# A change to a kernel

A Trainium2 kernel in raw Bass. Each change is traced through the code before it is run; then its result is given, and at the end why.

## The inputs

From the reference program:

~~~python
D_MODEL = 2048
BATCH = 1
SEQ = 256
DEPTH = 1
MIX_WIDTH = D_MODEL
RWKV_WIDTH = MIX_WIDTH // 2
RWKV_HEAD = 64
RWKV_HEADS = RWKV_WIDTH // RWKV_HEAD
DECAY_LORA = 64
AAA_LORA = 64
GATE_LORA = 160
RWKV_LN_EPS = 64e-5
ATT_WIDTH = MIX_WIDTH - RWKV_WIDTH
ATT_HEAD = 128
ATT_HEADS = ATT_WIDTH // ATT_HEAD
ATT_KV_HEADS = 2
IDX_HEADS = 16
IDX_HEAD = 64
TOPK_MAX = 256
Q_BLOCK = 128
ROPE_THETA = 500000.0
N_MEM = 256
CROSS_HEADS = 4
CROSS_HEAD = 128
D_FF = 4 * D_MODEL
NORM_EPS = 1e-5
RWKV_SPLITS = (RWKV_WIDTH, RWKV_WIDTH, RWKV_WIDTH, DECAY_LORA, AAA_LORA, GATE_LORA)
ATT_SPLITS = (ATT_WIDTH, ATT_KV_HEADS * ATT_HEAD, ATT_KV_HEADS * ATT_HEAD,
              IDX_HEADS * IDX_HEAD, IDX_HEAD, IDX_HEADS)
RWKV_COLS = sum(RWKV_SPLITS)
ATT_COLS = sum(ATT_SPLITS)
IN_COLS = RWKV_COLS + ATT_COLS
CHUNK = 64
N_META = 16
HEAD_DIM = 128
SB_HEADS = 8
FOX_HEADS = 8
SB_WIDTH = SB_HEADS * HEAD_DIM
FOX_WIDTH = FOX_HEADS * HEAD_DIM
MIX_WIDTH_2 = SB_WIDTH + FOX_WIDTH
def setup_inputs(seed=0):
    out = dict(first_inputs(seed))
    for name, value in second_inputs(seed + 1).items():
        if name != "x":
            out[name + "_2"] = value
    return out
def setup_inputs(seed=0):
    import zlib
    import numpy as np
    out = dict(_drawn_inputs(seed))
    spreads = {}
    factors = {'lnx_w': 3.428,
     'lnx_b': 3.432,
     'norm_cross': 7.908,
     'norm_mem': 5.568,
     'fox_q_gain_2': 5.643,
     'fox_k_gain_2': 6.148,
     'sb_out_gain_2': 8.11,
     'fox_out_gain_2': 13.262,
     'norm_ffn_2': 7.985}
    for name, (base, spread) in spreads.items():
        noise = np.random.default_rng([zlib.crc32(name.encode()), seed]).standard_normal(out[name].shape)
        drawn = base * np.exp(spread * noise) if base else spread * noise
        out[name] = jnp.asarray(drawn.astype(out[name].dtype))
    for name, factor in factors.items():
        out[name] = (out[name] * factor).astype(out[name].dtype)
    return out
~~~

## The kernel

This version passes the check below. Parts that the changes do not touch are left out, as marked.

~~~python
import numpy as np
import concourse.bass as bass
from concourse import mybir
from concourse.alu_op_type import AluOpType as ALU
from contextlib import ExitStack
FP32 = mybir.dt.float32
I32 = mybir.dt.int32
U32 = mybir.dt.uint32
FP32R = mybir.dt.float32r
ACT = mybir.ActivationFunctionType
AX = mybir.AxisListType.X
P = 128
D = 2048
SEQ = 256
TILES = SEQ // P
# ... lines 16 to 19 left out
R_W, R_HEAD = 1024, 64
R_HEADS = R_W // R_HEAD
# ... lines 22 to 43 left out
CHUNK = 512
# ... lines 45 to 86 left out
def build(nc, A, out):
    with ExitStack() as ctx:
# ... lines 89 to 98 left out
        with nc.sbuf_tensor("lasting", [P, BASE], FP32) as lasting, nc.sbuf_tensor("zone", [P, TOTAL - BASE], FP32) as zone_all:
            pass
        parts, place = {}, 0
        for name, off, n in (("w_hi", RING, PARTS * CHUNK), ("w_lo", RING + PARTS * CHUNK, PARTS * CHUNK),
# ... lines 103 to 105 left out
            if off > place:
                ctx.enter_context(nc.sbuf_tensor(f"space_{place}", [P, off - place], FP32))
            if n:
                parts[off] = ctx.enter_context(nc.sbuf_tensor(name, [P, n], FP32R))
            place = off + n
        ints = ctx.enter_context(nc.sbuf_tensor("ints", [P, 32], I32))
        acc = ctx.enter_context(nc.psum_tensor("acc", [P, 8, CHUNK], FP32))
        top = [0]
        def at(off, *shape):
            n = 1
            for s in shape:
                n *= s
            assert off + n <= TOTAL, (off, n)
            v = zone_all[:, off - BASE:off - BASE + n] if off >= BASE else lasting[:, off:off + n]
            assert off >= BASE or off + n <= BASE
            if len(shape) == 2:
                v = v.rearrange("p (a b) -> p a b", a=shape[0])
            if len(shape) == 3:
                v = v.rearrange("p (a b c) -> p a b c", a=shape[0], b=shape[1])
            return v
# ... lines 126 to 139 left out
        ident = take(P)
        tri = take(P)
        upper = take(P)
        upper16 = take(P)
        lower16 = take(P)
        lower_rest = take(P)
        halves = take(8)[:, 0:2]
# ... lines 147 to 150 left out
        small = take(552)
# ... lines 152 to 156 left out
        bank = lambda k: acc[:, k, :]
        ssum, var, rstd = small[:, 0:4], small[:, 4:8], small[:, 8:12]
        rmax, rsum, rinv = small[:, 12:20], small[:, 20:28], small[:, 28:36]
        invf = small[:, 36:52]
        posf = small[:, 52:54]
# ... lines 162 to 168 stand in the diff
        ang = small[:, 302:334].rearrange("p (t j) -> p t j", t=TILES)
        turns_i = ints[:, 0:32].rearrange("p (t j) -> p t j", t=TILES)
        zero_row = small[:, 334:335]
        yst = small[:, 424:488].rearrange("p (k t h) -> p k t h", k=2, t=TILES)
        kss = yst[:, 0]
        turn_tmp = small[:, 488:552].rearrange("p (k t j) -> p k t j", k=2, t=TILES)
# ... lines 175 to 186 left out
        key_t = at(z, TILES, R_W); z += TILES * R_W
        beta_t = at(z, TILES, R_W); z += TILES * R_W
        gate = at(z, TILES, R_W); z += TILES * R_W
        zs = z
        logd = at(z, R_W); z += R_W
        params = at(z, 4, R_W); z += 4 * R_W
        kk_sq = at(z, R_W)
        w0 = gate[:, 1]
# ... lines 195 to 207 stand in the diff
        qT = at(z, TILES, A_HEADS, P); z += SEQ * A_HEADS
        score = at(z, TILES, SEQ); z += TILES * SEQ
        left = at(z, SEQ); z += SEQ
# ... lines 211 to 214 left out
        cqT = at(Z + 2 * TILES * R_W, C_HEADS, SEQ)
        co = at(Z + 2 * TILES * R_W + C_HEADS * SEQ, TILES, C_W)
# ... lines 217 to 286 left out
        spots = [n * D for n in range(4)] + [base + (3 + n) * D for n in range(4)] + [X0 + n * D for n in range(4)]
# ... lines 288 to 347 left out
                     (64, 16, "norm_mix_2"), (80, 8, "sb_out_gain_2"), (88, 8, "fox_out_gain_2"), (96, 16, "norm_ffn_2"),
                     (112, 1, "fox_q_gain_2"), (113, 1, "fox_k_gain_2")]
        BIAS_ROW = 114
# ... lines 351 to 357 stand in the diff
            n = stage_no[name]
            inside = n if who == 0 else sum(s[who] for s in STAGES[:n])
            whole = len(STAGES) if who == 0 else sum(s[who] for s in STAGES)
            return (pair * whole + inside) * 2 + u + 1
        def g_wait(eng, pair, name, u, who):
# ... lines 363 to 371 stand in the diff
            else:
                with eng.Fori(0, n) as i:
                    body(i)
# ... lines 375 to 403 left out
        def _(sp):
            def stream(g):
                rows = g.w.rearrange("(s p) n -> p s n", p=P)
                def body(i):
                    for c in range(g.per_body):
                        width = g.widths[c]
                        for j in range(g.tiles):
# ... lines 411 to 413 left out
                            cols = bass.ds(i * (g.per_body * CHUNK) + g.col0 + c * CHUNK, width)
# ... lines 415 to 421 left out
            for row, rows, name in GAIN_ROWS:
                sp.dma_start(gain_rows[row:row + rows], A[name][0].rearrange("(s p) -> s p", p=P)).then_inc(s_gain, 16)
# ... lines 424 to 437 left out
        def _(pool):
# ... lines 439 to 446 left out
            def rests(*names):
                for name in names:
                    g = G[name]
                    def body(i):
                        for c in range(g.per_body):
                            width = g.widths[c]
                            for s in range(g.slabs):
                                slot, k = g.tile(i, c, s // SLOT_SLABS)[0], s % PARTS
                                pool.wait_ge(hi_ready, g.slab(i, c, s) + 1)
                                pool.tensor_tensor(w_lo[:, k, 0:width], ring[:, slot, s % SLOT_SLABS, 0:width],
                                                   w_hi[:, k, 0:width].bitcast(FP32), ALU.subtract).then_inc(lo_ready, 1)
# ... lines 458 to 469 left out
            step(pool.tensor_tensor(lower_rest, lower_rest, lower16, ALU.subtract))
            step(pool.memset(halves, 1.0))
            keep(halves, [[-64, 2]], 0, 1)
            keep(halves, [[64, 2]], 63, -1)
            for m, off in ((causal, 0), (strict, -1)):
                step(pool.memset(m, 0.0))
                for t in range(TILES):
# ... lines 477 to 482 stand in the diff
            def head_sums(dst, x, tmp):
                part, n = heads(tmp), R_HEAD // 2
                while n > 1:
                    step(TT(part[:, :, 0:n], x[:, :, 0:n], x[:, :, n:2 * n], ALU.add))
                    x, n = part, n // 2
                return TT(dst, part[:, :, 0], part[:, :, 1], ALU.add)
# ... lines 489 to 498 left out
            for t in range(TILES):
                for col, heads_n, width, half, stride in ((Q0, A_HEADS + A_KV, A_HEAD, 16, 1), (QI0, I_HEADS + 1, I_HEAD, 8, 2)):
# ... lines 501 to 508 left out
                    TT(x1, r[0], r[1], ALU.subtract)
                    step(TT(x2, r[2], r[3], ALU.add))
                step(pool.tensor_scalar(p[:, t, WI0:WI0 + I_HEADS], p[:, t, WI0:WI0 + I_HEADS], (I_HEADS * I_HEAD) ** -0.5, None, ALU.mult))
# ... lines 512 to 518 stand in the diff
                y = key_t[:, t]
                step(head_sums(yst[:, 0, t], heads(y), y_sq))
                step(pool.tensor_scalar(yst[:, 0, t], yst[:, 0, t], 1.0 / R_HEAD, None, ALU.mult))
# ... lines 522 to 524 left out
                pool.tensor_scalar(yst[:, 1, t], yst[:, 1, t], 1.0 / R_HEAD, 64e-5, ALU.mult, ALU.add).then_inc(s_yv, 1)
# ... lines 526 to 557 left out
        def _(act):
            step = Chain(act, s_act)
            def norm_start(name, src, rows=P, xn=xn):
                act.activation(xn[0:rows, 0], src(0), ACT.Square, accum_out=ssum[0:rows, 0:1]).then_inc(s_ss, 1)
            def norm_finish(name, src, rows=P, xn=xn):
                tiles = norm_tiles[name]
                act.wait_ge(s_var, norm_no[name] + 1)
                act.activation(rstd[0:rows, 0:tiles], var[0:rows, 0:tiles], ACT.Sqrt).then_inc(s_sd, 1)
                act.wait_ge(s_rstd, norm_no[name] + 1)
                if name != "final":
                    act.activation(xn[0:rows, 0], src(0), ACT.Copy, scale=var[0:rows, 0:1]).then_inc(s_xn, 1)
# ... lines 569 to 571 left out
            def hi(g, i, c, s, width=None):
                width = width or g.widths[min(c, len(g.widths) - 1)]
# ... lines 574 to 577 left out
                act.activation(w_hi[:, s % PARTS, 0:width], ring[:, slot, s % SLOT_SLABS, 0:width], ACT.Copy).then_inc(hi_ready, 1)
# ... lines 579 to 600 left out
            def round_turned(name, dst, gain, rows=P, tiles=TILES, slabs=SLABS, off=META, some=None):
                for t in some or range(tiles):
                    for k in range(slabs // 4):
# ... lines 604 to 606 left out
                        cols = slice(off + t * P, off + t * P + rows)
                        if gain is None:
                            act.activation(dst[:, 4 * k:4 * k + 4, cols], src, ACT.Copy).then_inc(s_xh, 1)
# ... lines 610 to 626 left out
            act.activation(small[:, 389:392], bank(0)[:, 112:115], ACT.Copy).then_inc(s_gains, 1)
# ... lines 628 to 678 left out
            for t in range(TILES):
# ... lines 680 to 682 left out
                act.activation(beta_t[:, t], beta_t[:, t], ACT.Sigmoid).then_inc(s_ae, 1)
                act.wait_ge(s_gd, t + 1)
                act.activation(gate[:, t], acc[:, 0:2].rearrange("p a b -> p (a b)"), ACT.Copy).then_inc(s_gate, 1)
                act.wait_ge(s_kss, t + 1)
                act.activation(kss[:, t], kss[:, t], ACT.Sqrt).then_inc(s_ksd, 1)
                act.wait_ge(s_cp, t + 1)
# ... lines 689 to 733 stand in the diff
            for t in range(TILES):
                act.wait_ge(s_qturn, t + 1)
                act.activation(qiT[:, t], acc[:, 2:4].rearrange("p a (j c) -> p (a j) c", c=P), ACT.Copy)
                act.activation(qT[:, t], acc[:, 4:6].rearrange("p a (j c) -> p (a j) c", c=P), ACT.Copy,
# ... lines 738 to 816 left out
            def reader_T(name, dsts, width, scale=1.0):
                g = G[name]
                def read(i, c):
                    chunk_done(act, g, c, i)
                    flat = dsts[c // 2].rearrange("p h c -> p (h c)")
                    for f in range(4):
                        at_, b = i * (8 * width) + (c % 2 * 4 + f) * width, 4 * (c % 2) + f
# ... lines 824 to 859 left out
            def stick_log(m):
                t, fox, hd = of(m)
# ... lines 862 to 869 left out
            def two_exps(m):
                t, fox, hd = of(m)
                pr = prob2[:, m % 3, 0:nk2(m)]
                if fox:
                    act.activation(pr, pr, ACT.Exp, bias=nmax[:, m % 3, 0:1], accum_out=psums[:, m % 4, 0:1]).then_inc(a_pr, 1)
                else:
                    act.activation(pr, stick[:, m % 3, 1, 0:nk2(m)], ACT.Exp).then_inc(a_pr, 1)
# ... lines 877 to 901 left out
            def read_scores(c):
                act.wait_ge(s_sp, c + 1)
                b = 4 * (c % 2)
                act.activation(scores[:, :, c * CHUNK:(c + 1) * CHUNK], acc[:, b:b + TILES], ACT.Copy).then_inc(s_sc, 1)
# ... lines 906 to 909 left out
            act.activation(coef[:, 0], coef[:, 0], ACT.Exp).then_inc(s_be, 1)
            for t in range(TILES):
# ... lines 912 to 914 left out
                for i in range(8):
# ... lines 916 to 923 left out
                    if t == 0 and i == 4:
                        act.wait_ge(s_bs, 2)
                        act.activation(coef[:, 1], coef[:, 1], ACT.Exp).then_inc(s_be, 1)
        @block.vector
        def _(dve):
            step = Chain(dve, s_vec)
            TT, TS, STT, RED = dve.tensor_tensor, dve.tensor_scalar, dve.scalar_tensor_tensor, dve.tensor_reduce
            def norm_scale(name, eps, rows=P, width=D, src=None, xn=xn, normed=None):
                tiles = norm_tiles[name]
                if src:
                    dve.drain()
                    dve.tensor_tensor_reduce(out=xn[:, 1], in0=src(1), in1=src(1), scale=1.0, scalar=0.0, op0=ALU.mult,
                                             op1=ALU.add, accum_out=ssum[:, 1:2]).then_inc(s_ss, 1)
                dve.wait_ge(s_ss, sums0[name] + tiles)
                TS(var[0:rows, 0:tiles], ssum[0:rows, 0:tiles], 1.0 / width, eps, ALU.mult, ALU.add).then_inc(s_var, 1)
                dve.wait_ge(s_sd, norm_no[name] + 1)
                dve.reciprocal(var[0:rows, 0:tiles], rstd[0:rows, 0:tiles]).then_inc(s_rstd, 1)
# ... lines 941 to 943 left out
            def rest_turned(name, dst, gain, rows=P, tiles=TILES, slabs=SLABS, off=META):
                for t in range(tiles):
                    for k in range(slabs // 4):
# ... lines 947 to 949 left out
                        cols = slice(off + t * P, off + t * P + rows)
# ... lines 951 to 988 left out
            for t in range(TILES):
                cur = p[:, t, 0:RWKV_COLS]
                step(TT(prev[:, t], prev[:, t], cur, ALU.subtract))
                step(TT(prev[:, t], prev[:, t], mu, ALU.mult))
                TT(cur, cur, prev[:, t], ALU.add).then_inc(s_mixed, 1)
# ... lines 994 to 1000 stand in the diff
                r_, k_ = p[:, t, 0:R_W], p[:, t, R_W:2 * R_W]
                a_, kk = beta_t[:, t], key_t[:, t]
# ... lines 1003 to 1005 left out
                TT(tmp, acc[:, 4:6].rearrange("p a b -> p (a b)"), w0, ALU.add).then_inc(s_zv, 1)
                dve.wait_ge(s_ad, t + 1)
                TT(a_, acc[:, 6:8].rearrange("p a b -> p (a b)"), params[:, 0], ALU.add).then_inc(s_av, 1)
                dve.wait_ge(s_ze, t + 1)
                dve.tensor_scalar_mul(logd, tmp, -E_HALF).then_inc(s_ld, 1)
# ... lines 1011 to 1021 left out
                step(TT(heads(kk), heads(kk), kss[:, t].unsqueeze(2).to_broadcast([P, R_HEADS, R_HEAD]), ALU.mult))
                step(TT(a_, a_, kk, ALU.mult))
                dve.wait_ge(s_cd, t + 1)
                TT(tmp, acc[:, 2:4].rearrange("p a b -> p (a b)"), logd, ALU.subtract).then_inc(s_cp, 1)
                dve.wait_ge(s_en, t + 1)
                STT(kk, kk, -1.0, tmp, ALU.mult, ALU.mult).then_inc(s_kd, 1)
                TT(a_, a_, logd, ALU.mult)
# ... lines 1029 to 1078 stand in the diff
                step(dve.tensor_copy(sc, causal[:, t, META:META + nk]))
                for i in range(I_HEADS // 2):
                    m = t * (I_HEADS // 2) + i
                    dve.wait_ge(s_rel, m + 1)
                    for j in range(2):
                        last = STT(sc, rel[:, m % 4, j, 0:nk], p[:, t, WI0 + 2 * i + j:WI0 + 2 * i + j + 1], sc,
                                   ALU.mult, ALU.add)
# ... lines 1086 to 1111 left out
            def finish_of(dst):
                def go(m):
                    step(dve.reciprocal(pinv[:, m % 4], psums[:, m % 4]))
                    TT(dst(m), bank(5 + m % 2)[:, 0:2 * P].rearrange("p (j d) -> p j d", j=2),
                       pinv[:, m % 4].unsqueeze(2).to_broadcast([P, 2, P]), ALU.mult).then_inc(a_done, 1)
# ... lines 1117 to 1128 left out
            def add_to_h(g, after={}):
                def body(i):
                    for c in range(g.per_body):
                        chunk_done(dve, g, c, i)
                        for t in range(TILES):
                            k = 2 * (c % 2) + t
                            cols = h[:, t, bass.ds(i * (g.per_body * CHUNK) + c * CHUNK, CHUNK)]
                            TT(cols, bank(k), cols, ALU.add).then_inc(acc_free[k], 1)
# ... lines 1137 to 1155 left out
            for half in range(2):
                g = G[f"up{half}"]
                def body(i):
                    for c in range(g.per_body):
# ... lines 1160 to 1167 left out
                        cols = bass.ds(i * (8 * SEQ) + c * (4 * SEQ), 4 * SEQ)
                        dve.tensor_copy(hid_hi[:, cols], square_now)
                        dve.drain()
                        TT(hid_lo[:, cols], square_now, hid_hi[:, cols].bitcast(FP32), ALU.subtract).then_inc(s_hid, 1)
# ... lines 1172 to 1210 left out
            def two_prepare(m):
                t, fox, hd = of(m)
# ... lines 1213 to 1223 left out
                TT(b, b, strict[:, t, 0:nk2(m)], ALU.add).then_inc(a_sm, 1)
            def two_finish(m):
                t, fox, hd = of(m)
                dst = merged[:, t, fox * W2 + hd * P:fox * W2 + (hd + 1) * P]
                src = bank(5 + m % 2)[:, 0:P]
                if fox:
                    step(dve.reciprocal(pinv[:, m % 4, 0:1], psums[:, m % 4, 0:1]))
                    TS(dst, src, pinv[:, m % 4, 0:1], None, ALU.mult).then_inc(a_done, 1)
                else:
                    dve.tensor_copy(dst, src).then_inc(a_done, 1)
# ... lines 1234 to 1266 left out
            def choose(t, c):
                hs, ks, js = slice(2 * c, 2 * c + 2), slice(4 * c, 4 * c + 4), slice(2 * c * E_TOP, 2 * (c + 1) * E_TOP)
                shape = [P, 2, E_TOP, E_TOP]
                rows = hot[:, js]
# ... lines 1271 to 1285 left out
                for q_ in range(2):
                    at_ = picked[:, 1 + q_, js].rearrange("p (h k) -> p h k", h=2).unsqueeze(3).to_broadcast(shape)
# ... lines 1288 to 1290 left out
                STT(experts[:, t, js], picked[:, 1, js], float(N_KEYS), picked[:, 2, js], ALU.mult, ALU.add).then_inc(s_ix0, 1)
# ... lines 1292 to 1337 left out
            for t in range(TILES):
                dve.wait_ge(rows_used[3], (2 * t + 1) * 8 + 9)
                for c in range(4):
                    cols = h[:, t, c * CHUNK:(c + 1) * CHUNK]
                    TT(cols, bank(4 * t + c), cols, ALU.add).then_inc(s_hb, 1)
        @block.tensor
        def _(pe):
# ... lines 1345 to 1347 left out
            def product(g, x, before={}):
                def body(i):
                    for c in range(g.per_body):
                        width = g.widths[c]
# ... lines 1352 to 1394 left out
            pe.transpose(bank(0)[:, 0:P], gain_rows, ident).then_inc(s_gt, 1)
# ... lines 1396 to 1417 left out
            for t in range(TILES):
# ... lines 1419 to 1421 left out
                for c in range(2):
                    cols = slice(c * CHUNK, (c + 1) * CHUNK)
                    last = pe.matmul(bank(4 + c), loraT[0:LORA_W, 0, tok], lora_up[0:LORA_W, 0, cols], start=True, stop=True)
                last.then_inc(s_zd, 1)
                for c in range(2):
                    cols = slice(c * CHUNK, (c + 1) * CHUNK)
# ... lines 1428 to 1431 left out
                for c in range(2):
                    cols = slice(c * CHUNK, (c + 1) * CHUNK)
                    pe.matmul(bank(c), loraT[:, 1, tok], lora_up[:, 1, cols], start=True, stop=False)
                    last = pe.matmul(bank(c), loraT[0:LORA_G - P, 2, tok], lora_up[0:LORA_G - P, 2, cols], start=False, stop=True)
                last.then_inc(s_gd, 1)
# ... lines 1437 to 1552 stand in the diff
                for k in range(A_KV):
                    last = pe.transpose(bank(1)[:, k * SEQ + t * P:k * SEQ + (t + 1) * P],
                                        p[:, t, K0 + k * P:K0 + (k + 1) * P], ident)
# ... lines 1556 to 1607 left out
            def dsa_scores(m):
                t, i = (m - M_DSA) // 4, (m - M_DSA) % 4
                nk = (t + 1) * P
                for j in range(2):
                    hd = 2 * i + j
# ... lines 1613 to 1709 left out
            def two_scores(m):
                t, fox, hd = of(m)
# ... lines 1712 to 1717 left out
            def two_values(m, j, n_):
                t, fox, hd = of(m)
                cols = slice(hd * P, (hd + 1) * P)
# ... lines 1721 to 1780 left out
~~~

## The check

Each version is built for the chip and then run in the instruction-level simulator with its race detector on. The run must end, and the outputs must be finite and agree with the reference within bounds. A version can fail by a data race, a semaphore race, a deadlock, NaN or inf, wrong values, a read of memory that it has not written, or a refusal by the build. The simulator fills memory that was never written with NaN and refuses most reads of bytes that still belong to an earlier tile.

## Change 1, to the kernel above

~~~diff
--- before.py
+++ after.py
@@ -162,7 +162,7 @@
         posi = ints[:, 0:2]
         m8 = small[:, 54:62]
         bonus = small[:, 78:110].rearrange("p (t h) -> p t h", t=TILES)
-        decayC = small[:, 110:174].rearrange("p (t h c) -> p t h c", t=TILES, h=R_HEADS)
+        decayC = small[:, 110:142].rearrange("p (t g c) -> p t g c", t=TILES, g=R_HEADS // 2)
         sincos = small[:, 174:238].rearrange("p (k t j) -> p k t j", k=2, t=TILES)
         rmean, rvar = small[:, 238:254], small[:, 254:270]
         turns_f = small[:, 270:302].rearrange("p (t j) -> p t j", t=TILES)
@@ -195,13 +195,15 @@
         lora_up = at(X0, 3, R_W)
         loraT = at(X0 + 3 * R_W, 3, SEQ)
         x_rest = X0 + 3 * R_W + 3 * SEQ
-        state = at(x_rest, R_W)
+        state = at(x_rest, R_HEADS // 2, R_HEAD)
         lnx = at(x_rest + R_W, 2, R_W)
         tmp = at(x_rest + 3 * R_W, R_W)
         n4 = 4 * P
         spots = [X0 + i * n4 for i in range(7)] + [x_rest + 3 * R_W + i * n4 for i in range(3)]
         spots += [zs + i * n4 for i in range(26 - len(spots))]
-        scr = [at(spot, 4, P) for spot in spots]
+        scr = [at(spot, n4) for spot in spots]
+        lower16c, lower_restc, upperc, upper16c = (m[:, 0:R_HEAD] for m in (lower16, lower_rest, upper, upper16))
+        tric, identc = upper[:, R_HEAD:P], upper16[:, R_HEAD:P]
         assert X0 + 7 * n4 <= x_rest and spots[9] + n4 <= X0 + 2 * XN
         z = Z + 3 * TILES * R_W
         qiT = at(z, TILES, I_HEADS // 2, P); z += SEQ * I_HEADS // 2
@@ -351,7 +353,7 @@
         gain_rows = at(TOTAL - P, P)
         STAGES = [("turned", 1, 1), ("pairs", 1, 0), ("square", 1, 1), ("fourth", 1, 1), ("eighth", 1, 1),
                   ("inverse", 1, 0), ("solve0", 1, 1), ("solve1", 1, 0), ("solve2", 1, 0), ("solve3", 1, 0),
-                  ("w_turned", 0, 1), ("sa0", 1, 0), ("state0", 1, 0), ("sa1", 1, 0), ("state1", 1, 0), ("y", 0, 1)]
+                  ("w_turned", 0, 1), ("sa0", 1, 0), ("state0", 1, 0), ("sa1", 1, 0), ("state1", 1, 0), ("y", 1, 0)]
         stage_no = {s[0]: n for n, s in enumerate(STAGES)}
         g_pe, g_ve, g_ac = sem("group_products"), sem("group_vector"), sem("group_scalar")
         def g_count(pair, name, u, who):
@@ -363,9 +365,18 @@
             if who == 0 or STAGES[stage_no[name]][who]:
                 eng.wait_ge((g_pe, g_ve, g_ac)[who], g_count(pair, name, u, who))
         PAIRS = [(t, q) for t in range(TILES) for q in (0, 2)]
-        (sAT, sBT, sKT, sRT, sD, sL, sDT, sAK, sRB, sRK, sX, sR, sY0) = range(13)
+        heads4 = lambda x: x.rearrange("p (j c) -> p j c", j=4)
+        pairs2 = lambda x: x.rearrange("p (h c) -> p h c", h=2)
         def S_(u, n):
-            return scr[u * 13 + n]
+            return scr[u * 10 + n]
+        def half_of(n, k, view):
+            return lambda u: view(S_(u, n)[:, k * 256:(k + 1) * 256])
+        gA, gB, gK, gR = (half_of(n, k, pairs2) for n in (0, 1) for k in range(2))
+        gD, gDT, gP, gPT = (half_of(n, k, heads4) for n in (2, 3) for k in range(2))
+        gX, gL, gAK, gRB = (half_of(n, k, heads4) for n in (4, 5) for k in range(2))
+        gRK, gSA = (half_of(6, k, heads4) for k in range(2))
+        gW = half_of(9, 0, pairs2)
+        gRight, gY0 = (lambda u, n=n: S_(u, n).rearrange("p (k j c) -> p k j c", k=2, j=4) for n in (7, 8))
         def loop(eng, n, body):
             if n == 1:
                 body(0)
@@ -477,6 +488,12 @@
                     keep(m[:, t, META:CTX], [[-1, SEQ]], t * P + off, 1, fill=NEG)
             pool.memset(zero_row, 0.0).then_inc(s_const, 1)
             step(pool.memset(eps_col, 1e-6))
+            for m in (upper, upper16, lower16, lower_rest):
+                step(pool.tensor_copy(m[R_HEAD:P, 0:R_HEAD], m[R_HEAD:P, R_HEAD:P]))
+            for m, full in ((tric, tri), (identc, ident)):
+                for c in range(2):
+                    rows = slice(c * R_HEAD, (c + 1) * R_HEAD)
+                    step(pool.tensor_copy(m[rows], full[rows, rows]))
             rests("in0", "cross_k", "cross_v", "in", "in_end")
             TT = pool.tensor_tensor
             heads = lambda x: x.rearrange("p (h n) -> p h n", n=R_HEAD)
@@ -512,7 +529,7 @@
                 pool.tensor_copy(keyI[:, t].rearrange("p (a d) -> p a d", a=2),
                                  p[:, t, KI0:KI0 + I_HEAD].unsqueeze(1).to_broadcast([P, 2, I_HEAD])).then_inc(s_rope, 1)
             for u in range(2):
-                g_wait(pool, len(PAIRS) - 1, "y", u, 2)
+                g_wait(pool, len(PAIRS) - 1, "y", u, 1)
             pool.wait_ge(s_lnx, 32)
             bc = lambda x: x.unsqueeze(2).to_broadcast([P, R_HEADS, R_HEAD])
             for t in range(TILES):
@@ -689,45 +706,33 @@
                 act.activation(tmp, tmp, ACT.Exp).then_inc(s_ea, 1)
                 c_all = acc[:, 2:4].rearrange("p a b -> p (a b)")
                 act.activation(logd, c_all, ACT.Exp, scale=-1.0).then_inc(s_en, 1)
-                act.activation(decayC[0:R_HEAD, t], bank(6)[0:R_HEAD, 0:2 * R_HEADS].rearrange("p (h c) -> p h c", c=2),
-                               ACT.Exp)
+                act.activation(decayC[:, t], bank(6)[:, 0:R_HEADS].rearrange("p (g c) -> p g c", c=2), ACT.Exp)
                 act.wait_ge(s_kd, t + 1)
                 act.activation(tmp, c_all, ACT.Exp).then_inc(s_ep, 1)
             for n, (t, q) in enumerate(PAIRS):
-                def copy(u, dst, b):
+                def copy(dst, b):
                     return act.activation(dst, b, ACT.Copy)
                 for u in range(2):
                     g_wait(act, n, "turned", u, 0)
-                    B = 4 * u
-                    copy(u, S_(u, sKT)[0:64], bank(B + 2)[0:64].rearrange("p (j c) -> p j c", j=4))
-                    copy(u, S_(u, sRT)[0:64], bank(B + 3)[0:64].rearrange("p (j c) -> p j c", j=4)).then_inc(g_ac, 1)
-                b4 = lambda k: bank(k).rearrange("p (j c) -> p j c", j=4)
-                for u in range(2):
-                    B = 4 * u
+                    copy(S_(u, 1), bank(4 * u + 3)).then_inc(g_ac, 1)
+                for u in range(2):
+                    cols = slice((q + u) * 256, (q + u) * 256 + 256)
+                    copy(S_(u, 7)[:, 0:256], key_t[:, t, cols])
                     g_wait(act, n, "square", u, 0)
-                    copy(u, S_(u, sKT), b4(B + 1))
-                    copy(u, S_(u, sBT), b4(B + 2))
-                    cols = slice((q + u) * 256, (q + u) * 256 + 256)
-                    copy(u, S_(u, sR)[:, :, 0:64], key_t[:, t, cols].rearrange("p (j c) -> p j c", j=4))
-                    copy(u, S_(u, sR)[:, :, 64:128], b4(B + 3)[:, :, 0:64]).then_inc(g_ac, 1)
-                for u in range(2):
-                    B = 4 * u
+                    copy(S_(u, 3), bank(4 * u))
+                    copy(S_(u, 7)[:, 256:512], bank(4 * u + 1)[:, 0:256]).then_inc(g_ac, 1)
+                for u in range(2):
                     g_wait(act, n, "fourth", u, 0)
-                    copy(u, S_(u, sD), b4(B + 1))
-                    copy(u, S_(u, sDT), b4(B + 2)).then_inc(g_ac, 1)
+                    copy(S_(u, 2), bank(4 * u + 1)).then_inc(g_ac, 1)
                 for u in range(2):
                     g_wait(act, n, "eighth", u, 0)
-                    copy(u, S_(u, sKT), b4(4 * u + 1)).then_inc(g_ac, 1)
+                    copy(gP(u), heads4(bank(4 * u + 1)[:, 0:256])).then_inc(g_ac, 1)
                 for u in range(2):
                     g_wait(act, n, "solve0", u, 0)
-                    copy(u, S_(u, sY0), b4(4 * u + 1)).then_inc(g_ac, 1)
+                    copy(S_(u, 8), bank(4 * u + 1)).then_inc(g_ac, 1)
                 for u in range(2):
                     g_wait(act, n, "w_turned", u, 0)
-                    copy(u, S_(u, sAT)[0:64], b4(4 * u)[0:64]).then_inc(g_ac, 1)
-                for u in range(2):
-                    g_wait(act, n, "y", u, 0)
-                    cols = slice((q + u) * 256, (q + u) * 256 + 256)
-                    copy(u, key_t[:, t, cols].rearrange("p (j c) -> p j c", j=4), b4(4 * u + 1)[:, :, 0:64]).then_inc(g_ac, 1)
+                    copy(gW(u), pairs2(bank(4 * u)[:, 0:256])).then_inc(g_ac, 1)
             act.wait_ge(s_kturn, 1)
             act.activation(kiT, bank(0)[:, 0:SEQ], ACT.Copy)
             act.activation(kT, bank(1).rearrange("p (k s) -> p k s", k=A_KV), ACT.Copy).then_inc(s_kT2, 1)
@@ -994,7 +999,7 @@
             dve.wait_ge(s_lt, 1)
             step(dve.tensor_copy(loraT[:, 0:2], acc[:, 4:6, 0:SEQ]))
             dve.tensor_copy(loraT[0:LORA_G - P, 2], bank(6)[0:LORA_G - P, 0:SEQ]).then_inc(s_lT, 1)
-            step(dve.memset(state[0:R_HEAD], 0.0))
+            step(dve.memset(state, 0.0))
             dve.wait_ge(s_par, 16 * 5)
             heads = lambda x: x.rearrange("p (h n) -> p h n", n=R_HEAD)
             for t in range(TILES):
@@ -1029,50 +1034,57 @@
                 TT(k_, k_, logd, ALU.mult)
                 dve.wait_ge(s_ep, t + 1)
                 TT(r_, r_, tmp, ALU.mult).then_inc(s_el, 1)
-            b4 = lambda k: bank(k).rearrange("p (j c) -> p j c", j=4)
-            m4 = lambda m: m.unsqueeze(1).to_broadcast([P, 4, P])
+            four = lambda x: x.rearrange("p (h e) c -> p e h c", e=2)
+            m4 = lambda m: m.unsqueeze(1).unsqueeze(1).to_broadcast([P, 2, 2, R_HEAD])
+            def pair_of(u, m):
+                return acc[:, 4 * u:4 * u + 2, m * P:(m + 1) * P].rearrange("p e (h c) -> p e h c", h=2)
             for n, (t, q) in enumerate(PAIRS):
                 for u in range(2):
-                    B = 4 * u
                     g_wait(dve, n, "turned", u, 0)
-                    dve.tensor_copy(S_(u, sAT)[0:64], b4(B)[0:64])
-                    dve.tensor_copy(S_(u, sBT)[0:64], b4(B + 1)[0:64]).then_inc(g_ve, 1)
-                for u in range(2):
-                    B = 4 * u
+                    dve.tensor_copy(S_(u, 0), bank(4 * u + 2)).then_inc(g_ve, 1)
+                for u in range(2):
                     g_wait(dve, n, "pairs", u, 0)
-                    TT(S_(u, sD), b4(B), m4(lower16), ALU.mult)
-                    TT(S_(u, sL), b4(B), m4(lower_rest), ALU.mult)
-                    step(TT(S_(u, sDT), b4(B + 1), m4(upper16), ALU.mult))
-                    TT(S_(u, sX), S_(u, sDT), m4(ident), ALU.add)
-                    TT(S_(u, sAK), b4(B + 2), m4(upper), ALU.mult)
-                    TT(S_(u, sRB), b4(B + 3), m4(tri), ALU.mult).then_inc(g_ve, 1)
+                    TT(four(gD(u)), pair_of(u, 0), m4(lower16c), ALU.mult)
+                    step(TT(four(gDT(u)), pair_of(u, 1), m4(upper16c), ALU.mult))
+                    TT(four(gL(u)), pair_of(u, 0), m4(lower_restc), ALU.mult)
+                    TT(four(gX(u)), four(gDT(u)), m4(identc), ALU.add)
+                    TT(four(gAK(u)), pair_of(u, 2), m4(upperc), ALU.mult)
+                    TT(four(gRB(u)), pair_of(u, 3), m4(tric), ALU.mult).then_inc(g_ve, 1)
                 for u in range(2):
                     g_wait(dve, n, "square", u, 0)
-                    TT(S_(u, sRK), b4(4 * u), m4(tri), ALU.mult).then_inc(g_ve, 1)
-                for name in ("fourth", "eighth", "inverse"):
+                    TT(four(gRK(u)), acc[:, 4 * u + 2:4 * u + 4, 0:P].rearrange("p e (h c) -> p e h c", h=2), m4(tric),
+                       ALU.mult).then_inc(g_ve, 1)
+                for name, b, k in (("fourth", 0, 0), ("eighth", 0, 0), ("inverse", 0, 0)):
                     for u in range(2):
                         g_wait(dve, n, name, u, 0)
-                        TT(S_(u, sX), b4(4 * u), S_(u, sX), ALU.add).then_inc(g_ve, 1)
+                        TT(gX(u), heads4(bank(4 * u)[:, 0:256]), gX(u), ALU.add).then_inc(g_ve, 1)
                 for u in range(2):
                     g_wait(dve, n, "solve0", u, 0)
-                    dve.tensor_copy(S_(u, sDT), b4(4 * u + 2)).then_inc(g_ve, 1)
+                    dve.tensor_copy(gDT(u), heads4(bank(4 * u + 2)[:, 0:256])).then_inc(g_ve, 1)
                 for name in ("solve1", "solve2", "solve3"):
                     for u in range(2):
                         g_wait(dve, n, name, u, 0)
                         g_wait(dve, n, "solve0", u, 2)
-                        TT(S_(u, sR), b4(4 * u + 3), S_(u, sY0), ALU.add).then_inc(g_ve, 1)
+                        TT(S_(u, 7), bank(4 * u + 3), S_(u, 8), ALU.add).then_inc(g_ve, 1)
                 for c in range(2):
                     rows = slice(64 * c, 64 * c + 64)
                     for u in range(2):
                         g_wait(dve, n, f"sa{c}", u, 0)
-                        TT(S_(u, sKT)[rows, :, 0:64], b4(4 * u + 2)[rows, :, 0:64], S_(u, sR)[rows, :, 64:128],
-                           ALU.add).then_inc(g_ve, 1)
+                        TT(four(gSA(u))[rows], acc[rows, 4 * u + 2:4 * u + 4, 0:P].rearrange("p e (h c) -> p e h c", h=2),
+                           four(gRight(u)[rows, 1]), ALU.add).then_inc(g_ve, 1)
                     for u in range(2):
                         g_wait(dve, n, f"state{c}", u, 0)
-                        st = state[0:64, (q + u) * 256:(q + u + 1) * 256].rearrange("p (j v) -> p j v", j=4)
-                        step(TT(st, st, b4(4 * u + 3)[0:64, :, 0:64], ALU.add))
-                        dec = decayC[0:64, t, 4 * (q + u):4 * (q + u) + 4, c:c + 1].to_broadcast([64, 4, 64])
-                        TT(st, st, dec, ALU.mult).then_inc(g_ve, 1)
+                        gs = slice(2 * (q + u), 2 * (q + u) + 2)
+                        st = state[:, gs]
+                        step(TT(st, st, pairs2(bank(4 * u)[:, 256:384]), ALU.add))
+                        TT(st, st, decayC[:, t, gs, c:c + 1].to_broadcast([P, 2, R_HEAD]), ALU.mult).then_inc(g_ve, 1)
+                for u in range(2):
+                    g_wait(dve, n, "y", u, 0)
+                    cols = slice((q + u) * 256, (q + u) * 256 + 256)
+                    y = key_t[:, t, cols].rearrange("p (h e c) -> p e h c", h=2, e=2)
+                    step(dve.tensor_copy(key_t[:, t, cols], bank(4 * u + 1)[:, 0:256]))
+                    TT(y, acc[:, 4 * u + 2:4 * u + 4, 256:384].rearrange("p e (h c) -> p e h c", h=2), y,
+                       ALU.add).then_inc(g_ve, 1)
             for t in range(TILES):
                 nk = (t + 1) * P
                 sc = score[:, t, 0:nk]
@@ -1437,116 +1449,131 @@
                 pe.wait_ge(s_ld, t + 1)
                 for c in range(2):
                     pe.matmul(bank(2 + c), tri, logd[:, c * CHUNK:(c + 1) * CHUNK], start=True, stop=True)
-                for hd in range(R_HEADS):
-                    last = pe.matmul(bank(6)[0:R_HEAD, 2 * hd:2 * hd + 2], logd[:, hd * R_HEAD:(hd + 1) * R_HEAD], halves,
-                                     start=hd == 0, stop=True, skip_group_check=True)
+                for g in range(R_HEADS // 2):
+                    last = pe.matmul(bank(6)[:, 2 * g:2 * g + 2], logd[:, g * P:(g + 1) * P], halves,
+                                     start=g == 0, stop=True, skip_group_check=True)
                 last.then_inc(s_cd, 1)
             pe.wait_ge(s_el, TILES)
+            chunks = [slice(64 * c, 64 * c + 64) for c in range(2)]
             for n, (t, q) in enumerate(PAIRS):
-                b4 = lambda k: bank(k).rearrange("p (j c) -> p j c", j=4)
-                V = lambda u, j: p[:, t, 2 * R_W + (q + u) * 256 + j * 64:2 * R_W + (q + u) * 256 + (j + 1) * 64]
-                K = lambda u, j: p[:, t, R_W + (q + u) * 256 + j * 64:R_W + (q + u) * 256 + (j + 1) * 64]
-                R = lambda u, j: p[:, t, (q + u) * 256 + j * 64:(q + u) * 256 + (j + 1) * 64]
-                AK_ = lambda u, j: key_t[:, t, (q + u) * 256 + j * 64:(q + u) * 256 + (j + 1) * 64]
-                BT_ = lambda u, j: beta_t[:, t, (q + u) * 256 + j * 64:(q + u) * 256 + (j + 1) * 64]
-                S0 = lambda u, j: state[0:64, (q + u) * 256 + j * 64:(q + u) * 256 + (j + 1) * 64]
-                def mm(b, j, lhsT, rhs, start=True, stop=True, rows=slice(0, P), width=P, check=False):
-                    return pe.matmul(b4(b)[rows, j, 0:width], lhsT, rhs, start=start, stop=stop, skip_group_check=check)
+                def own_cols(x, u, j):
+                    first = (q + u) * 256 + j * 64
+                    return x[:, t, first:first + 64]
+                V = lambda u, j: own_cols(p[:, :, 2 * R_W:3 * R_W], u, j)
+                K = lambda u, j: own_cols(p[:, :, R_W:2 * R_W], u, j)
+                B_ = lambda u, j: own_cols(beta_t, u, j)
+                def mm(out, lhsT, rhs, start=True, stop=True, check=False):
+                    return pe.matmul(out, lhsT, rhs, start=start, stop=stop, skip_group_check=check)
+                def by_chunk(b, j, lhsT, rhs, off=0, start=True, stop=True, check=False):
+                    for rows in chunks:
+                        last = mm(bank(b)[rows, off + j * 64:off + (j + 1) * 64], lhsT[rows, j], rhs[rows], start, stop, check)
+                    return last
+                def both_parts(b, j, lhsT, rhs):
+                    for rows in chunks:
+                        last = mm(bank(b)[rows].rearrange("p (k j c) -> p k j c", k=2, j=4)[:, :, j], lhsT[rows, j], rhs[rows, :, j])
+                    return last
+                def by_head(b, off, hp, left, right):
+                    for e in range(2):
+                        for rows in chunks:
+                            last = mm(bank(b + e)[rows, off + hp * 64:off + (hp + 1) * 64],
+                                      left[chunks[e], hp, rows], right[chunks[e], hp, rows])
+                    return last
                 def after(prev_stage, u):
                     g_wait(pe, n, prev_stage, u, 1)
                     g_wait(pe, n, prev_stage, u, 2)
                 for u in range(2):
                     if n:
                         g_wait(pe, n - 1, "state1", u, 1)
-                        g_wait(pe, n - 1, "y", u, 2)
-                    for b, src in enumerate((AK_, BT_, K, R)):
-                        for j in range(4):
-                            last = pe.transpose(b4(4 * u + b)[0:64, j], src(u, j), ident)
+                        g_wait(pe, n - 1, "y", u, 1)
+                    for b, src in enumerate((key_t, beta_t, p[:, :, R_W:2 * R_W], p[:, :, 0:R_W])):
+                        for hp in range(2):
+                            first = (q + u) * 256 + hp * P
+                            last = pe.transpose(bank(4 * u + 2 + b // 2)[:, (b % 2) * 256 + hp * P:(b % 2) * 256 + (hp + 1) * P],
+                                                src[:, t, first:first + P], ident)
                     last.then_inc(g_pe, 1)
                 for u in range(2):
                     after("turned", u)
-                    at_, bt, kt, rt = (S_(u, x) for x in (sAT, sBT, sKT, sRT))
+                    for hp in range(2):
+                        for m, (left, right) in enumerate(((gA, gB), (gB, gA), (gK, gA), (gB, gR))):
+                            last = by_head(4 * u, m * P, hp, left(u), right(u))
+                    last.then_inc(g_pe, 1)
+                for u in range(2):
+                    after("pairs", u)
+                    for hp in range(2):
+                        by_head(4 * u + 2, 0, hp, gK(u), gR(u))
                     for j in range(4):
-                        mm(4 * u, j, at_[0:64, j], bt[0:64, j])
-                        mm(4 * u + 1, j, bt[0:64, j], at_[0:64, j])
-                        mm(4 * u + 2, j, kt[0:64, j], at_[0:64, j])
-                        last = mm(4 * u + 3, j, bt[0:64, j], rt[0:64, j])
-                    last.then_inc(g_pe, 1)
-                for u in range(2):
-                    after("pairs", u)
-                    for j in range(4):
-                        mm(4 * u, j, S_(u, sKT)[0:64, j], S_(u, sRT)[0:64, j])
-                        mm(4 * u + 1, j, S_(u, sDT)[:, j], S_(u, sD)[:, j])
-                        mm(4 * u + 2, j, S_(u, sD)[:, j], S_(u, sDT)[:, j])
-                        last = mm(4 * u + 3, j, S_(u, sAK)[:, j], V(u, j), width=64)
+                        by_chunk(4 * u, j, gDT(u), gD(u)[:, j])
+                        by_chunk(4 * u, j, gD(u), gDT(u)[:, j], off=256)
+                        last = by_chunk(4 * u + 1, j, gAK(u), V(u, j))
                     last.then_inc(g_pe, 1)
                 for u in range(2):
                     after("square", u)
                     for j in range(4):
-                        mm(4 * u, j, S_(u, sKT)[:, j], S_(u, sX)[:, j])
-                        mm(4 * u + 1, j, S_(u, sBT)[:, j], S_(u, sKT)[:, j])
-                        last = mm(4 * u + 2, j, S_(u, sKT)[:, j], S_(u, sBT)[:, j])
+                        by_chunk(4 * u, j, gP(u), gX(u)[:, j])
+                        by_chunk(4 * u + 1, j, gPT(u), gP(u)[:, j])
+                        last = by_chunk(4 * u + 1, j, gP(u), gPT(u)[:, j], off=256)
                     last.then_inc(g_pe, 1)
                 for u in range(2):
                     after("fourth", u)
                     for j in range(4):
-                        mm(4 * u, j, S_(u, sD)[:, j], S_(u, sX)[:, j])
-                        last = mm(4 * u + 1, j, S_(u, sDT)[:, j], S_(u, sD)[:, j])
+                        by_chunk(4 * u, j, gD(u), gX(u)[:, j])
+                        last = by_chunk(4 * u + 1, j, gDT(u), gD(u)[:, j])
                     last.then_inc(g_pe, 1)
                 for u in range(2):
                     after("eighth", u)
                     for j in range(4):
-                        last = mm(4 * u, j, S_(u, sKT)[:, j], S_(u, sX)[:, j])
+                        last = by_chunk(4 * u, j, gP(u), gX(u)[:, j])
                     last.then_inc(g_pe, 1)
                 for u in range(2):
                     after("inverse", u)
                     for j in range(4):
-                        mm(4 * u + 1, j, S_(u, sX)[:, j], S_(u, sR)[:, j])
-                        last = mm(4 * u + 2, j, S_(u, sL)[:, j], S_(u, sX)[:, j])
+                        both_parts(4 * u + 1, j, gX(u), gRight(u))
+                        last = by_chunk(4 * u + 2, j, gL(u), gX(u)[:, j])
                     last.then_inc(g_pe, 1)
                 for a, b in (("solve0", "solve1"), ("solve1", "solve2"), ("solve2", "solve3")):
                     for u in range(2):
                         after(a, u)
-                        y = S_(u, sY0) if a == "solve0" else S_(u, sR)
+                        y = gY0(u) if a == "solve0" else gRight(u)
                         for j in range(4):
-                            last = mm(4 * u + 3, j, S_(u, sDT)[:, j], y[:, j])
+                            last = both_parts(4 * u + 3, j, gDT(u), y)
                         last.then_inc(g_pe, 1)
                 for u in range(2):
                     after("solve3", u)
-                    for j in range(4):
-                        last = pe.transpose(b4(4 * u)[0:64, j], S_(u, sR)[:, j, 0:64], ident)
+                    for hp in range(2):
+                        last = pe.transpose(bank(4 * u)[:, hp * P:(hp + 1) * P], S_(u, 7)[:, hp * P:(hp + 1) * P], ident)
                     last.then_inc(g_pe, 1)
-                for c in range(2):
-                    rows = slice(64 * c, 64 * c + 64)
+                for c, rows in enumerate(chunks):
                     for u in range(2):
                         if c == 0:
                             after("w_turned", u)
                             for j in range(4):
-                                mm(4 * u + 1, j, S_(u, sRK)[:, j], V(u, j), start=j == 0, stop=False, width=64, check=True)
+                                by_chunk(4 * u + 1, j, gRK(u), V(u, j), start=j == 0, stop=False, check=True)
                         else:
                             after("state0", u)
-                        for j in range(4):
-                            last = mm(4 * u + 2, j, S_(u, sAT)[0:64, j, rows], S0(u, j), rows=rows, width=64)
+                        for hp in range(2):
+                            for e in range(2):
+                                last = mm(bank(4 * u + 2 + e)[rows, hp * 64:(hp + 1) * 64], gW(u)[chunks[e], hp, rows],
+                                          state[chunks[e], 2 * (q + u) + hp])
                         last.then_inc(g_pe, 1)
                     for u in range(2):
+                        after(f"sa{c}", u)
+                        for hp in range(2):
+                            for e in range(2):
+                                mm(bank(4 * u + 2 + e)[rows, 256 + hp * 64:256 + (hp + 1) * 64], gR(u)[chunks[e], hp, rows],
+                                   state[chunks[e], 2 * (q + u) + hp])
                         for j in range(4):
-                            mm(4 * u + 1, j, S_(u, sRT)[0:64, j, rows], S0(u, j), start=False, stop=False, rows=rows,
-                               width=64, check=True)
-                        after(f"sa{c}", u)
-                        for j in range(4):
-                            mm(4 * u + 3, j, BT_(u, j)[rows], S_(u, sKT)[rows, j, 0:64], start=True, stop=False,
-                               rows=slice(0, 64), width=64)
-                            last = mm(4 * u + 3, j, K(u, j)[rows], V(u, j)[rows], start=False, stop=True,
-                                      rows=slice(0, 64), width=64)
+                            hp, e = j // 2, j % 2
+                            new = bank(4 * u)[chunks[e], 256 + hp * 64:256 + (hp + 1) * 64]
+                            mm(new, B_(u, j)[rows], gSA(u)[rows, j], start=True, stop=False, check=True)
+                            last = mm(new, K(u, j)[rows], V(u, j)[rows], start=False, stop=True, check=True)
                         last.then_inc(g_pe, 1)
                 for u in range(2):
                     for j in range(4):
-                        last = mm(4 * u + 1, j, S_(u, sRB)[:, j], S_(u, sKT)[:, j, 0:64], start=False, stop=j == 3,
-                                  width=64, check=True)
+                        last = by_chunk(4 * u + 1, j, gRB(u), gSA(u)[:, j], start=False, stop=j == 3, check=True)
                     last.then_inc(g_pe, 1)
             for u in range(2):
                 g_wait(pe, len(PAIRS) - 1, "state1", u, 1)
-                g_wait(pe, len(PAIRS) - 1, "y", u, 2)
+                g_wait(pe, len(PAIRS) - 1, "y", u, 1)
             pe.wait_ge(s_rope, TILES)
             for t in range(TILES):
                 pe.transpose(bank(0)[:, t * P:(t + 1) * P], keyI[:, t], ident)
~~~

### Trace

1. Hunks in order.
- `decayC`: 64 to 32 columns of `small`, now [P, t, 8, 2].
- `state` becomes [P, 8, 64]. `scr` slots are flat (512 columns). Compact masks are views of `lower16`, `lower_rest`, `upper`, `upper16`; `tric` and `identc` are their right halves.
- `STAGES`: "y" moves from scalar to vector.
- Slot map: 10 per u, with half-slot views `gA`..`gW` and `gRight`, `gY0` on whole slots.
- Pool: copies build the compact masks. Its final wait is on "y" who=1.
- ACT: fewer, wider copies; the y copy is gone.
- DVE: masks, `gSA` and y on [e, h] views; solves and state on the new layout.
- PE: head pairs on partition halves, in banks 4u..4u+3.

2. Space. `S_(u, n)` reaches index 19 of 26 spots. `state` takes 512 of the 1024 columns before `lnx`. `decayC` needs 2·8·2 = 32 columns, 110:142, below `sincos` at 174. No overlap arises.

3. Masks. Are the right halves read before being overwritten? The first loop copies `m[R_HEAD:P, R_HEAD:P]` left for all four masks; only afterwards do `tric` and `identc` overwrite the right halves of `upper` and `upper16`. Each half gets `full[rows, rows]`, its own diagonal block. These copies follow the `s_const` increment, so what orders DVE's reads? Each is a `step`, and they precede `rests("in0", ...)` in Pool's program, whose `lo_ready` feeds the projections upstream of "turned". The body of `Chain` is left out; the eps memset uses the same call. No failure is shown.

4. Semaphore counts. ACT increments per u: turned, square, fourth, eighth, solve0, w_turned, six, matching the six who=2 flags. The DVE flags are turned, pairs, square, fourth, eighth, inverse, solve0 to solve3, sa0, state0, sa1, state1, y = 15, and the DVE code increments once for each, u=0 then u=1. For n=0, "y", u=1 gives (0+14)·2+2 = 30, the last DVE count of the pair. PE increments all 16 stages. The removed waits on ACT's y increment have their replacement in PE's and Pool's `g_wait(..., "y", u, 1)`. The counts close.

5. "turned". For b=0..3 the banks are 4u+2, 4u+2, 4u+3, 4u+3 at column 0 or 256. DVE copies bank 4u+2 into slot 0 (`gA`, `gB`), ACT bank 4u+3 into slot 1 (`gK`, `gR`). A transpose of 128 columns puts head e of pair hp on partitions 64e..64e+63, so head j = 2·hp + e.

6. ACT now writes `S_(u, 7)[:, 0:256]` before its "square" wait. Could n−1 still be reading slot 7? ACT has already waited for "turned" of n, and PE issued that only after "state1" and "y" of n−1 on DVE, which follow DVE's last read in `sa1`. At n=0 slot 7 of u=0 is `tmp`, whose last DVE use increments `s_el`, awaited by PE. Closed for the printed users.

7. "pairs". `by_head` writes `bank(b + e)[rows, ...]`: row tile e has its own bank, so different row tiles do not meet in one bank. Four m times 128 fills 512 columns. DVE's `pair_of` reads [p, e, h, c], and `four` is "p (h e) c -> p e h c", so the axes agree. The masks broadcast over both. X reads `gDT` after its `step`.

8. `by_chunk` puts both row tiles in one bank, but chunk c writes partitions 64c..64c+63. The Trainium skill (PSUM) measures the collision for two row tiles in one bank × quadrant; these quadrants differ. Closed.

9. Squares and solves. bank 4u holds `gDT`ᵀ·`gD` and its transpose, copied to slot 3 (`gP`, `gPT`). "fourth" writes bank 4u+1 in two halves, into slot 2. "eighth" uses 256 columns. `both_parts` writes [k, j, c] strided, matching `gRight` and `gY0`. Each ACT or DVE read of a bank is awaited through `after` before PE reuses it.

10. Accumulation in bank 4u+1. At j=0 each chunk starts, clearing the bits on its own quadrants; j=1..3 find clear bits and overwrite, and RB then adds. No other start touches this bank before "y". In `new`, each start is followed at once by its closing matmul, so another head's bit clearing harms no open sum. Closed.

11. "sa" and the state term. For c, PE writes `bank(4 * u + 2 + e)[rows, hp * 64:...]`, DVE reads it as [e, h], and `four(gSA(u))` and `four(gRight(u)[rows, 1])` are also [e, h]. PE then waits for `sa{c}` and writes R·state at `bank(4 * u + 2 + e)[rows, 256 + hp * 64:...]`. sa1 starts only on the other partitions, so chunk 0's data remains. The state update reads bank 4u columns 256:384 as [hp, 64], with e on partitions, matching `state[:, gs]` and `decayC`. Closed.

12. "y" on DVE. Does the view of the second operand match? The destination is `key_t[:, t, cols].rearrange("p (h e c) -> p h e c", h=2, e=2)`: axis 1 is h, axis 2 is e. The source is `acc[:, 4 * u + 2:4 * u + 4, 256:384].rearrange("p e (h c) -> p e h c", h=2)`: axis 1 is the bank, e, and axis 2 is h. Both have shape [128, 2, 2, 64], so nothing refuses.
- Index (0,0): head 0 to head 0.
- Index (0,1): source e=0, h=1 is head 2; destination h=0, e=1 is head 1.
- Index (1,0): source head 1 goes to head 2.
- Index (1,1): head 3 to head 3.

13. Is the source order perhaps already swapped? Step 11's write has e choosing the bank and hp the 64-column block; `gR(u)[chunks[e], hp, rows]` and `state[chunks[e], 2 * (q + u) + hp]` are head 2·hp+e. The copy from bank 4u+1 is in j order, so `key_t` is in (h e c) order. The swap is real: heads 1 and 2 of every group of four exchange their R·state contribution.

14. Size of the error. At t=0, c=0 the state is zero and the swap changes nothing. From chunk 1 onwards the state is nonzero and differs per head, so 8 of 16 heads get another head's inter-chunk term for three quarters of the tokens. The per-head normalisation, with `lnx_w` scaled by 3.428, does not remove it. All values stay finite.

15. Forecast: no unordered access or illegal operand appears in the printed lines. The certain fault, on every schedule, is the axis order in the final y addition, seen as wrong output values.

Verdict before the run: it gives wrong values (chance of passing: 4 in 100).

### Result

The version passed the check. It also gave the right result on a Trainium2 chip.

## Why change 1 passed

A near version failed with a data race:

~~~text
PsumBankConflict: PSUM bank conflict (core 0): DVE READ(acc) and the earlier PE WRITE(acc) both use PSUM bank 2, partitions 0-31, and nothing orders them: the earlier instruction is PE instruction #1898 and engine DVE is only synchronized with PE instructions through #1883.
Prior Instruction I-14739 :  PE Matmult out=[dt.float32@acc_set+1344:[[4096, 64], [1, 64]]] in=[dt.float32@lasting_set+18720:[[23520, 64], [1, 64]], dt.float32@lasting_set+15712:[[23520, 64], [1, 64]]] start_tensor_calc=True stop_tensor_calc=True tile_size=(64, 64) tile_position=(0, 0) 
[cut]
~~~

From that version to this one:

~~~diff
--- before.py
+++ after.py
@@ -1557,9 +1557,9 @@
                         last.then_inc(g_pe, 1)
                     for u in range(2):
+                        after(f"sa{c}", u)
                         for hp in range(2):
                             for e in range(2):
                                 mm(bank(4 * u + 2 + e)[rows, 256 + hp * 64:256 + (hp + 1) * 64], gR(u)[chunks[e], hp, rows],
                                    state[chunks[e], 2 * (q + u) + hp])
-                        after(f"sa{c}", u)
                         for j in range(4):
                             hp, e = j // 2, j % 2
~~~

The easiest break is PSUM banks 4u+2 and 4u+3. DVE reads columns 0:128 of both for `gSA`, while PE has R·state to write at `256 + hp * 64` in the same banks and partitions. `after(f"sa{c}", u)`, placed ahead of those matmuls, makes PE wait for DVE's `sa{c}` increment first.

The near version has that wait below them. Its message names offset 1344 = 2·512 + 320: bank 2, column 256 + 64, hence u=0, e=0, hp=1, on 64 partitions at `tile_position=(0, 0)`, hence c=0. DVE's own wait on `sa0` covers PE only up to the product it reads. Counting matmuls from #1883 as the end of u=0's `sa0`, u=1 adds 8 + 4, and the third R·state matmul is #1898. The DVE read is not printed in full; likely it is the `four(gSA(u))` addition.

Disjoint columns do not help. The rule is the message's and the Trainium skill's on PSUM: two engines on one bank × quadrant must be ordered. The skill measured errors and wrong data for such overlaps on trn2; the near version on a chip is not run.

Head order holds too: bank index e and column block hp meet `key_t` viewed as "p (h e c) -> p e h c".

The trace in hindsight. Step 12 went wrong. It quoted the destination as ending in "p h e c" and built a head swap on that. The line reads `y = key_t[:, t, cols].rearrange("p (h e c) -> p e h c", h=2, e=2)`, so destination and source are both [e, h] and every head gets its own term. The quotation was not checked against the line; `four`, with the same output order, was a hint. Steps 13 to 15 inherit the error: the layouts in step 13 are right, but the swap is not there, nor is the error sized in step 14.

Step 11 stated that PE waits for `sa{c}` before R·state, but set no question on it: that wait is what keeps DVE's read and PE's write in the same banks apart. The counts in step 4 (6 scalar, 15 vector, 16 product stages, and 30) stand on recount.

To carry over. When a regrouping puts a new matmul's columns into a PSUM bank that another engine is still reading, find the wait that precedes the matmul, since separate columns do not separate accesses. Before reporting an axis swap, compare both rearrange strings with the printed lines character by character.
